# A change to a kernel

A Trainium2 kernel in Tile. Each change is traced through the code before it is run; then its result is given, and at the end why.

## The inputs

From the reference program:

~~~python
D_MODEL = 1024
BATCH = 1
SEQ = 512
DEPTH = 1
ATTN_HEAD_DIM = 64
ATTN_Q_HEADS = 16
ATTN_KV_HEADS = 2
ATTN_GROUP = ATTN_Q_HEADS // ATTN_KV_HEADS
ATTN_WIDTH = ATTN_Q_HEADS * ATTN_HEAD_DIM
ATTN_KV_WIDTH = ATTN_KV_HEADS * ATTN_HEAD_DIM
WINDOW = 128
ATTN_BLOCK = 128
HGRN_EXPAND = 128
HGRN_HEADS = D_MODEL // HGRN_EXPAND
HGRN_K = HGRN_EXPAND
HGRN_V = D_MODEL // HGRN_HEADS
HGRN_KEY_WIDTH = HGRN_HEADS * HGRN_K
HGRN_WIDTH = HGRN_HEADS * HGRN_V
CHUNK = 64
FFN_HIDDEN = -(-(8 * D_MODEL) // (3 * 256)) * 256
EPS = 1e-6
NEG_INF = -1e30
IN_SPLITS = (ATTN_WIDTH, ATTN_KV_WIDTH, ATTN_KV_WIDTH,
             HGRN_KEY_WIDTH, HGRN_KEY_WIDTH, HGRN_WIDTH, HGRN_WIDTH,
             D_MODEL, D_MODEL)
IN_WIDTH = sum(IN_SPLITS)
kernel_name = "hybrid_swa_sink_hgrn2_gated_block"
_drawn_inputs = setup_inputs
def setup_inputs(seed: int = 0) -> dict:
    key = jax.random.key(seed)
    ks = jax.random.split(key, 20)
    D, F = D_MODEL, FFN_HIDDEN
    nrm = lambda k, shape, fan_in: jax.random.normal(k, shape, jnp.float32) * fan_in ** -0.5
    gain = lambda k, shape: 1.0 + 0.05 * jax.random.normal(k, shape, jnp.float32)
    return {
        "x": jax.random.normal(ks[0], (BATCH, SEQ, D), jnp.float32),
        "norm_mix_g": gain(ks[1], (DEPTH, D)),
        "w_in": nrm(ks[2], (DEPTH, D, IN_WIDTH), D),
        "b_in": 0.01 * jax.random.normal(ks[3], (DEPTH, IN_WIDTH), jnp.float32),
        "attn_sinks": 0.5 * jax.random.normal(ks[4], (DEPTH, ATTN_Q_HEADS), jnp.float32),
        "hgrn_lb_logits": gain(ks[5], (DEPTH + 1, HGRN_KEY_WIDTH)),
        "hgrn_norm_g": gain(ks[6], (DEPTH, HGRN_WIDTH)),
        "w_branch_attn": nrm(ks[7], (DEPTH, ATTN_WIDTH, D), ATTN_WIDTH),
        "w_branch_hgrn": nrm(ks[8], (DEPTH, HGRN_WIDTH, D), HGRN_WIDTH),
        "w_out": nrm(ks[9], (DEPTH, D, D), D),
        "norm_ffn_g": gain(ks[10], (DEPTH, D)),
        "w_ffn_gate": nrm(ks[11], (DEPTH, D, F), D),
        "w_ffn_up": nrm(ks[12], (DEPTH, D, F), D),
        "w_ffn_down": nrm(ks[13], (DEPTH, F, D), F),
        "norm_final_g": gain(ks[14], (D,)),
    }
def setup_inputs(seed=0):
    import zlib
    import numpy as np
    out = dict(_drawn_inputs(seed))
    spreads = {}
    factors = {'b_in': 5.456, 'attn_sinks': 8.0, 'hgrn_lb_logits': 8.0, 'hgrn_norm_g': 3.5}
    for name, (base, spread) in spreads.items():
        noise = np.random.default_rng([zlib.crc32(name.encode()), seed]).standard_normal(out[name].shape)
        drawn = base * np.exp(spread * noise) if base else spread * noise
        out[name] = __import__('jax').numpy.asarray(drawn.astype(out[name].dtype))
    for name, factor in factors.items():
        out[name] = (out[name] * factor).astype(out[name].dtype)
    return out
~~~

## The kernel

This version passes the check below. Parts that the changes do not touch are left out, as marked.

~~~python
from contextlib import ExitStack, nullcontext
import concourse.bass as bass
import concourse.tile as tile
from concourse import mybir
from concourse._compat import with_exitstack
from concourse.masks import make_identity
F32 = mybir.dt.float32
F32R = mybir.dt.float32r
U32 = mybir.dt.uint32
AF = mybir.ActivationFunctionType
ALU = mybir.AluOpType
AX = mybir.AxisListType
P = 128
S = 512
NT = S // P
D = 1024
KD = D // P
HID = 2816
NF = HID // P
EPS = 1e-6
NEG = -1e30
C_K, C_V, C_HQ, C_HF, C_HI, C_HG, C_GA, C_GB = (
    1024, 1152, 1280, 2304, 3328, 4352, 5376, 6400)
NP = NF // 2
TAIL_P = 2
WARM = 28
AHEAD = 2
CST_PAD, TOP_PAD = 192, 480
class Weights:
    def __init__(self, nc, pool, units):
        self.nc, self.pool = nc, pool
        self.units = units
        self.raw = {}
        self.grans = []
        for u, (kind, *_rest) in enumerate(units):
            self.grans += [(u, kind, 0), (u, kind, 1)]
        self.ready = {}
        self.done = 0
        self.pos = 0
    def load(self, u):
        if u >= len(self.units) or u in self.raw:
            return
        kind, w, c0 = self.units[u]
        t = self.pool.tile([P, 2048], F32, tag="raw", bufs=2, name=f"raw{u}")
        if kind in ("r1", "r2"):
            self.nc.sync.dma_start(
                t.rearrange("p (f n) -> p f n", f=2),
                w[c0 * P:(c0 + 2) * P, :].rearrange("(f p) n -> p f n", p=P))
        elif kind == "n":
            k0, n0 = c0
            self.nc.sync.dma_start(
                t.rearrange("p (k n) -> p k n", k=4),
                w[k0 * P:(k0 + 4) * P, n0:n0 + 512].rearrange("(k p) n -> p k n", p=P))
        else:
            self.nc.sync.dma_start(
                t.rearrange("p (k n) -> p k n", k=KD),
                w[:, c0:c0 + 256].rearrange("(k p) n -> p k n", p=P))
        self.raw[u] = t
    def load_half(self, u, half):
        kind, w, c0 = self.units[u]
        if u not in self.raw:
            self.raw[u] = self.pool.tile([P, 2048], F32, tag="raw", bufs=2, name=f"raw{u}")
        self.nc.sync.dma_start(
            self.raw[u].rearrange("p (k n) -> p k n", k=KD)[:, :, half * P:half * P + P],
            w[:, c0 + half * P:c0 + half * P + P].rearrange("(k p) n -> p k n", p=P))
    def split(self, i, pool=None, bufs=3, high=None, low=None, low_after=None):
        u, kind, half = self.grans[i]
        self.load(u)
        if u:
            self.load(u + 1)
        nc, raw = self.nc, self.raw[u]
        if kind == "c":
            src = raw.rearrange("p (k n) -> p k n", k=KD)[:, :, half * P:(half + 1) * P]
            shape = dict(k=KD)
        else:
            n = 256 if kind == "k" else 512
            src = raw[:, half * 1024:(half + 1) * 1024].rearrange("p (k n) -> p k n", n=n)
            shape = dict(n=n)
        size = 1024
        if kind in ("r1", "r2"):
            self.sums(kind, half, raw)
            if kind == "r1" and not half:
                src, size = src[:, 0:1, :], 512
        pool = pool or self.pool
        h = pool.tile([P, 1024], F32R, tag="wh", bufs=bufs, name=f"wh{i}")
        l = pool.tile([P, 1024], F32R, tag="wl", bufs=bufs, name=f"wl{i}")
        hv = h[:, 0:size].rearrange("p (k n) -> p k n", **shape)
        lv = l[:, 0:size].rearrange("p (k n) -> p k n", **shape)
        if high is None:
            nc.scalar.activation(hv, src, AF.Copy)
        else:
            high.tensor_copy(hv, src)
        with low_after or nullcontext():
            (low or nc.vector).tensor_tensor(lv, src, hv.bitcast(F32), ALU.subtract)
        self.ready[i] = (hv, lv)
        self.done = i + 1
    def sums(self, kind, half, raw):
        b11, b12, b21, b22 = (raw[:, 512 * i:512 * i + 512] for i in range(4))
        add = lambda o, i0, i1: self.nc.vector.tensor_tensor(o, i0, i1, ALU.add)
        if kind == "r1":
            if not half:
                add(b11, b11, b12)
        elif not half:
            add(b12, b12, b22)
        else:
            add(b22, b11, b12)
            add(b21, b21, b22)
    def get(self, limit=None):
        i = self.pos
        self.pos += 1
        last = min(i + AHEAD, len(self.grans) - 1 if limit is None else limit)
        while self.done <= last:
            self.split(self.done)
        return self.ready.pop(i)
@with_exitstack
def block_kernel(ctx: ExitStack, tc: tile.TileContext, x, norm_mix_g, w_in, b_in,
                 attn_sinks, hgrn_lb_logits, hgrn_norm_g, w_branch_attn, w_branch_hgrn,
                 w_out, norm_ffn_g, w_ffn_gate, w_ffn_up, w_ffn_down, norm_final_g, out):
    nc = tc.nc
    dve, pool_e, pe = nc.vector, nc.gpsimd, nc.tensor
    tables = dict(last=None)
    def raw_ins(ins):
        return getattr(ins, "ins", ins)
    def act(out_, in_, func, **kw):
        if func not in (AF.Sigmoid, AF.Exp, AF.Ln):
            return nc.scalar.activation(out_, in_, func, **kw)
        if tables["last"] is None:
            ins = nc.scalar.activation(out_, in_, func, **kw)
        else:
            with tc.issue_after(tables["last"]):
                ins = nc.scalar.activation(out_, in_, func, **kw)
        tables["last"] = raw_ins(ins)
        return ins
    tt, stt = dve.tensor_tensor, dve.scalar_tensor_tensor
    x2, out2 = x[0], out[0]
    w_in, w_ba, w_bh, w_out = w_in[0], w_branch_attn[0], w_branch_hgrn[0], w_out[0]
    w_g, w_u, w_d = w_ffn_gate[0], w_ffn_up[0], w_ffn_down[0]
    def newpool(name, side, space=None):
        kw = dict(space=space) if space is not None else {}
        kw["reuse_waits"] = "tile"
        return tc.alloc_tile_pool(name=name, bufs=1, side=side, **kw)
    units = [("c", w_in, C_K), ("c", w_in, 0)]
    for p in range(1, 4):
        units += [("c", w_in, 256 * p), ("c", w_in, C_GA + 256 * (p - 1))]
    units += [("c", w_in, C_GA + 768)]
    for p in range(4):
        units += [("k", w_in, C_HI + 256 * p), ("c", w_in, C_HF + 256 * p),
                  ("c", w_in, C_HQ + 256 * p), ("c", w_in, C_HG + 256 * p)]
    for p in range(4):
        units += [("c", w_ba, 256 * p)]
    units += [("c", w_in, C_GB), ("c", w_in, C_GB + 256)]
    for p in range(4):
        units += [("c", w_bh, 256 * p)]
        if p < 2:
            units += [("c", w_in, C_GB + 512 + 256 * p)]
    units += [("n", w_out, (k0, n0)) for n0 in (0, 512) for k0 in (0, 4)]
    ffn = []
    for p in range(NP):
        ffn += [("g", p)] + ([("d", p - 1)] if 0 < p < NP - 1 else []) + [("u", p)]
    ffn += [("d", NP - 2), ("d", NP - 1)]
    for kind, p in ffn:
        units += [("r1", w_d, 2 * p) if kind == "d" else
                  ("c", w_g if kind == "g" else w_u, 256 * p)]
    units += [("r2", w_d, 2 * p) for p in range(NP)]
    cst = newpool("cst", "left")
    cst.tile([P, CST_PAD // 4], F32, name="pad")
    top = newpool("top", "right")
    top.tile([P, TOP_PAD // 4], F32, name="toppad")
    wpool = newpool("w", "left")
    upool = newpool("u", "left")
    W = Weights(nc, wpool, units)
    ident = cst.tile([P, P], F32, name="ident")
    make_identity(nc, ident)
    ones = cst.tile([P, P], F32, name="ones")
    dve.memset(ones, 1.0)
    neghalf = cst.tile([P, 16], F32, name="neghalf")
    dve.memset(neghalf, -0.5)
    low = cst.tile([P, P], F32, name="low")
    pool_e.affine_select(low, ones, pattern=[[-1, P]], compare_op=ALU.is_ge, fill=0.0,
                         base=0, channel_multiplier=1)
    up = cst.tile([P, P], F32, name="up")
    pool_e.affine_select(up, ones, pattern=[[1, P]], compare_op=ALU.is_ge, fill=0.0,
                         base=0, channel_multiplier=-1)
    low_m = low.bitcast(U32).unsqueeze(1).broadcast_to([P, NT, P])
    up_m = up.bitcast(U32).unsqueeze(1).broadcast_to([P, NT, P])
    uh = upool.tile([P, KD, S], F32R, name="uh")
    ul = upool.tile([P, KD, S], F32R, name="ul")
    hib = upool.tile([P, D], F32, name="hib")
    reset = upool.tile([P, S], F32, name="reset")
# ... lines 190 to 193 left out
    def ps1(shape, name):
        return psum.tile(shape, F32, tag="s1", bufs=3, name=name)
    def ps2(shape, name):
        return psum.tile(shape, F32, tag="s2", bufs=1, name=name)
    def psb(shape, name):
        return psum.tile(shape, F32, tag="big", bufs=3, name=name)
    xt = spool.tile([P, NT, D], F32, name="xt")
    rows = spool.tile([90, P], F32, name="rows")
    grow = spool.tile([8, P], F32, name="grow")
    def asrows(v):
        return v.rearrange("a (r c) -> (a r) c", c=P)
    def load_x(t):
        nc.sync.dma_start(xt[:, t, :], x2[t * P:(t + 1) * P, :])
    nc.scalar.dma_start(grow, asrows(norm_mix_g))
    load_x(0)
# ... lines 209 to 214 left out
    W.load_half(1, 1)
    nc.sync.dma_start(rows[0:58, :], asrows(b_in))
    nc.sync.dma_start(rows[58:66, :], asrows(norm_ffn_g))
    nc.sync.dma_start(rows[66:74, :], asrows(hgrn_norm_g))
    nc.sync.dma_start(rows[74:90, :], asrows(hgrn_lb_logits))
    sinks = cst.tile([P, 16], F32, name="sinks")
    nc.sync.dma_start(sinks, attn_sinks.broadcast_to([P, 16]))
    nc.sync.dma_start(hib, b_in[0:1, C_HI:C_HI + D].broadcast_to([P, D]))
    pg = psb([P, P], "pg")
    for _ in range(WARM):
        pe.transpose(pg, ident, ident)
    prm = cst.tile([P, 90], F32, name="prm")
    g_mix = cst.tile([P, 8], F32, name="g_mix")
    def rms_scale(dst, ssq, n, tmp):
        dve.tensor_scalar(tmp, ssq, 1.0 / n, EPS, ALU.mult, ALU.add)
        pool_e.tensor_tensor(dst, tmp, neghalf[:, 0:tmp.shape[-1]], ALU.pow)
    ssq = spool.tile([P, NT], F32, name="ssq")
    rstd = spool.tile([P, NT], F32, name="rstd")
    def normalize(t):
        junk = spool.tile([P, D], F32, tag="junk", bufs=2, name="junk")
        act(junk, xt[:, t, :], AF.Square, accum_out=ssq[:, t:t + 1])
        rms_scale(rstd[:, t:t + 1], ssq[:, t:t + 1], D, ssq[:, t:t + 1])
        return raw_ins(dve.tensor_scalar(xt[:, t, :], xt[:, t, :], rstd[:, t:t + 1], None,
                                         ALU.mult))
    def transposed(half):
        xs = [ps1([P, 2, 256], "xs") for _ in range(3)] + [ps2([P, 4, 256], "xs")]
        views = [xs[j % 4][:, j // 4, :] for j in range(KD)]
        for t2 in range(2):
            t = 2 * half + t2
            if half == 0:
                normalize(t)
            for j in range(KD):
                pe.transpose(views[j][:, t2 * P:t2 * P + P], xt[:, t, j * P:(j + 1) * P],
                             ident)
        return views, xs[3][:, 2, 0:90]
    def split_u(half, views):
        hs = slice(half * 256, half * 256 + 256)
        for j in range(KD):
            ins = act(uh[:, j, hs], views[j], AF.Copy, scale=g_mix[:, j:j + 1])
            ins2 = stt(ul[:, j, hs], views[j], g_mix[:, j:j + 1], uh.bitcast(F32)[:, j, hs],
                ALU.mult, ALU.subtract)
        return raw_ins(ins), raw_ins(ins2)
    def project_half(ps, w, half):
        (wh, wl), hs = w, slice(half * 256, half * 256 + 256)
        for k in range(KD):
            pe.matmul(ps[:, hs], wh[:, k, :], uh[:, k, hs], start=k == 0, stop=False)
            pe.matmul(ps[:, hs], wh[:, k, :], ul[:, k, hs], start=False, stop=False)
        for k in range(KD):
            pe.matmul(ps[:, hs], wl[:, k, :], uh[:, k, hs], start=False, stop=k == KD - 1)
    pe.transpose(pg[:, 0:8], grow, ident[0:8, 0:8])
    copied = raw_ins(act(g_mix, pg[:, 0:8], AF.Copy))
    views, _ = transposed(0)
    W.split(0)
    with tc.issue_after(copied):
        W.split(1, low=pool_e)
    after_h, after_l = split_u(0, views)
    with tc.issue_after(after_h):
        for t in (2, 3):
            scaled_x = normalize(t)
    views, pp = transposed(1)
    psk, psv0 = psb([P, S], "ps_k"), psb([P, S], "ps_v")
    w0, w1 = W.get(limit=1), W.get(limit=1)
    project_half(psk, w0, 0)
    project_half(psv0, w1, 0)
    split_u(1, views)
    pe.transpose(pp, rows, ident[0:90, 0:90])
    dve.tensor_copy(prm, pp)
    with tc.issue_after(after_l):
        W.split(2, high=dve, low_after=tc.issue_after(scaled_x))
    w2 = W.get(limit=2)
    psq0 = ps1([P, S], "ps_q0")
    project_half(psq0, w2, 0)
    project_half(psk, w0, 1)
    project_half(psv0, w1, 1)
    project_half(psq0, w2, 1)
    g_ffn, g_hn, lg0, lg1 = prm[:, 58:66], prm[:, 66:74], prm[:, 74:82], prm[:, 82:90]
    sink8 = cst.tile([P, 16], F32, name="sink8")
    dve.tensor_scalar(sink8, sinks, 8.0, None, ALU.mult)
    spool.release()
    gpool = newpool("gates", "left")
    ypool = newpool("y", "right")
    h0 = newpool("h0", "right")
    h1 = newpool("h1", "right")
    ap = newpool("attn", "right")
    m1 = gpool.tile([P, KD, S], F32, name="m1")
    yh = ypool.tile([P, KD, S], F32R, tag="h", name="yh")
    yl = ypool.tile([P, KD, S], F32R, tag="l", name="yl")
    lb = cst.tile([P, 8], F32, name="lb")
    omlb = cst.tile([P, 8], F32, name="omlb")
    nhfb = cst.tile([P, 8], F32, name="nhfb")
    def lower_bounds():
        lmx = h1.tile([P, 8], F32, name="lmx")
        le = h1.tile([P, 16], F32, name="le")
        lsum = h1.tile([P, 8], F32, name="lsum")
        tt(lmx, lg0, lg1, ALU.max)
        tt(le[:, 0:8], lg0, lmx, ALU.subtract)
        tt(le[:, 8:16], lg1, lmx, ALU.subtract)
        act(le, le, AF.Exp)
        tt(lsum, le[:, 0:8], le[:, 8:16], ALU.add)
        dve.reciprocal(lsum, lsum)
        tt(lb, le[:, 0:8], lsum, ALU.mult)
        dve.tensor_scalar(omlb, lb, -1.0, 1.0, ALU.mult, ALU.add)
        dve.tensor_scalar(nhfb, prm[:, C_HF // P:C_HF // P + 8], -1.0, None, ALU.mult)
    def bias(col):
        return prm[:, col // P:col // P + 1]
    def mm3(ps, wh, wl, ah, al):
        for k in range(KD):
            pe.matmul(ps, wh[:, k, :], ah[:, k, :], start=k == 0, stop=False)
            pe.matmul(ps, wh[:, k, :], al[:, k, :], start=False, stop=False)
            pe.matmul(ps, wl[:, k, :], ah[:, k, :], start=False, stop=k == KD - 1)
            if k in (2, 5):
                yield
    def mm3n(ps, ah, al, t, wh, wl, k0, first, last, nk=4):
        ts = slice(t * P, (t + 1) * P)
        for k in range(nk):
            pe.matmul(ps, ah[:, k0 + k, ts], wh[:, k, :], start=first and k == 0, stop=False)
            pe.matmul(ps, ah[:, k0 + k, ts], wl[:, k, :], start=False, stop=False)
            pe.matmul(ps, al[:, k0 + k, ts], wh[:, k, :], start=False,
                      stop=last and k == nk - 1)
    def project(evac, ah=uh, al=ul):
        wh, wl = W.get()
        ps = psb([P, S], "ps_big")
        yield from mm3(ps, wh, wl, ah, al)
        evac(ps)
        yield
    khh = [ap.tile([P, S], F32R, name=f"khh{g}") for g in range(2)]
    kll = [ap.tile([P, S], F32R, name=f"kll{g}") for g in range(2)]
    vhl = [ap.tile([P, NT, P], F32R, name=f"vhl{g}") for g in range(2)]
# ... lines 343 to 345 left out
        for half in range(2):
            hs = slice(half * 64, half * 64 + 64)
            act(khh[g][hs], psk[gs], AF.Identity, bias=bk[gs])
        for half in range(2):
            stt(kll[g][half * 64:half * 64 + 64], psk[gs], bk[gs], khh[g].bitcast(F32)[gs],
                ALU.add, ALU.subtract)
    vT = ap.tile([P, 2, S], F32, tag="yq", bufs=1, name="vT")[:, 0, :]
    act(vT, psv0, AF.Identity, bias=bias(C_V))
    def values():
        psv = ps1([P, NT, P], "psv")
        for n in range(NT):
            pe.transpose(psv[:, n, :], vT[:, n * P:(n + 1) * P], ident)
        for g in range(2):
            gs = slice(g * 64, g * 64 + 64)
            act(vhl[g][:, :, 0:64], psv[:, :, gs], AF.Copy)
            tt(vhl[g][:, :, 64:128], psv[:, :, gs], vhl[g].bitcast(F32)[:, :, 0:64],
               ALU.subtract)
    qsts = {}
    def evac_q(c):
        def go(ps):
            bq = bias(c)
            for par in range(2):
                q = ap.tile([P, S], F32R, tag="q", bufs=8, name="qst")
                rs = slice(par * 64, par * 64 + 64)
                ot = slice(64 - par * 64, 128 - par * 64)
                act(q[rs], ps[rs], AF.Identity, bias=bq[rs])
                stt(q[ot], ps[rs], bq[rs], q.bitcast(F32)[rs], ALU.add, ALU.subtract)
                qsts[c // 64 + par] = q
        return go
    def evac_ga(j):
        def go(ps):
            act(m1[:, j, :], ps, AF.Identity, bias=bias(C_GA + P * j))
        return go
    yqs, sts, terms_of = {}, {}, {}
    def scores(i, n):
# ... lines 381 to 391 left out
        st = ap.tile([P, 4, 129], F32, tag="S", bufs=2, name="st")
# ... lines 393 to 398 left out
        mx = ap.tile([P, 4], F32, tag="mx", bufs=2, name="mx")
        dve.tensor_reduce(mx, st, AX.X, ALU.max)
        dve.tensor_scalar(mx, mx, -0.125, None, ALU.mult)
        sm = ap.tile([P, 4], F32, tag="sm", bufs=2, name="sm")
# ... lines 403 to 409 left out
    def probs(i, n):
# ... lines 411 to 414 left out
        ph = ap.tile([P, 4, P], F32R, tag="ph", bufs=2, name="ph")
        pl = ap.tile([P, 4, P], F32R, tag="pl", bufs=2, name="pl")
# ... lines 417 to 420 left out
        else:
            cur, prev = [], []
            for nm, src in (("h", ph), ("l", pl)):
                c = ap.tile([P, 4, P], F32R, tag="c" + nm, bufs=1, name="c" + nm)
# ... lines 425 to 427 left out
                v = ap.tile([P, 4, P], F32R, tag="v" + nm, bufs=1, name="v" + nm)
# ... lines 429 to 435 left out
    def outputs(i, n):
        g = i // 2
        ns = slice(n * P, (n + 1) * P)
        if n == 0:
            yqs[i] = ap.tile([P, 2, S], F32, tag="yq", bufs=1, name="yq")
# ... lines 441 to 445 left out
        lo = ap.tile([64, 4, P], F32, tag="lo", bufs=1, name="lo")
# ... lines 447 to 455 left out
    def open_hgrn():
        ap.release()
        pools["o"] = newpool("o", "left")
        pools["h"] = newpool("h2", "right")
        pools["of"] = pools["o"].tile([P, KD, S], F32, name="of")
        pools["aT"] = [pools["h"].tile([P, NT, P], F32, name=f"aT{i}") for i in range(2)]
        for a in pools["aT"]:
            pool_e.memset(a, 0.0)
    def v8(z):
        return z.rearrange("p (n c) -> p n c", c=64)
    def v42(z):
        return z.rearrange("p (s two c) -> p s two c", two=2, c=64)
    hd_state = [dict() for _ in range(8)]
    vals = {}
    def T(tag, shape=(P, S), bufs=1, pool=None):
        return (pool or pools["h"]).tile(list(shape), F32, tag=tag, bufs=bufs, name=tag)
    def evac_f(hd):
        def go(ps):
            z = hd_state[hd]
            z["sn"], z["lf"] = T("sn", bufs=2, pool=h0), T("lf", bufs=4, pool=h1)
            act(z["lf"], ps, AF.Sigmoid, bias=bias(C_HF + P * hd))
            act(z["sn"], ps, AF.Sigmoid, bias=nhfb[:, hd:hd + 1], scale=-1.0)
            dve.tensor_scalar(z["lf"], z["lf"], omlb[:, hd:hd + 1], lb[:, hd:hd + 1],
                              ALU.mult, ALU.add)
        return go
    def evac_hq(hd):
        def go(ps):
            q = hd_state[hd]["q"] = T("q", bufs=2, pool=h0)
            bq = bias(C_HQ + P * hd)
            act(q, ps, AF.Sigmoid, bias=bq)
            stt(q, ps, bq, q, ALU.add, ALU.mult)
        return go
    def evac_hg(hd):
        def go(ps):
            sg = hd_state[hd]["sg"] = T("sg", bufs=4)
            act(sg, ps, AF.Sigmoid, bias=bias(C_HG + P * hd))
            act(m1[:, hd, :], m1[:, hd, :], AF.Sigmoid)
        return go
# ... lines 494 to 506 left out
    def hgrn_log(hd):
        z = hd_state[hd]
        act(z["lf"], z["lf"], AF.Ln)
    def hgrn_prep(hd):
# ... lines 511 to 524 left out
        EB = b
# ... lines 526 to 535 left out
        KS, QS = e, EB
# ... lines 537 to 544 left out
    def hgrn_intra(hd):
# ... lines 546 to 555 left out
        A = pools["aT"][hd % 2]
# ... lines 557 to 562 left out
    def hgrn_keys(hd):
        z = hd_state[hd]
        pk = ps1([P, 3, P], "pk")
        for s in range(3):
            pe.transpose(pk[:, s, :], z["KS"][:, s * P:(s + 1) * P], ident)
        kT = z["kT"] = T("kT", (P, 3, P))
        act(kT, pk, AF.Copy)
    def hgrn_states(hd):
        z = hd_state[hd]
        vs = z["v"] = vals[hd // 2][:, :, (hd % 2) * P:(hd % 2) * P + P]
        pu = ps1([P, 3, P], "pu")
        for s in range(3):
            pe.matmul(pu[:, s, :], z["kT"][:, s, :], vs[:, s, :], start=True, stop=True)
        st = z["st"] = T("st", (P, 3, P))
        dve.tensor_copy(st[:, 0, :], pu[:, 0, :])
        for s in (1, 2):
            stt(st[:, s, :], st[:, s - 1, :], z["dec2"][:, s:s + 1], pu[:, s, :],
                ALU.mult, ALU.add)
    def hgrn_outputs(hd):
        z = hd_state[hd]
        A = pools["aT"][hd % 2]
# ... lines 584 to 595 left out
    def hgrn_gate(hd):
        z = hd_state[hd]
        pt = ps1([P, NT, P], "pot")
        for s in range(NT):
            pe.transpose(pt[:, s, :], z["sq"][:, s, :], ident)
        stt(pools["of"][:, hd, :], pt.rearrange("p s c -> p (s c)"), g_hn[:, hd:hd + 1],
            z["sg"], ALU.mult, ALU.mult)
    def evac_ya(j):
        def go(ps):
            tt(m1[:, j, :], ps, m1[:, j, :], ALU.mult)
        return go
    def stream():
# ... lines 608 to 617 left out
        for p in range(4):
            yield from values_hgrn(p)
            for ev in (evac_f, evac_hq, evac_hg):
                for a in range(2):
                    yield from project(ev(2 * p + a))
        for j in range(KD):
            yield from project(evac_ya(j), yh, yl)
    beside = {}
    def at(slot, f, *args):
        beside.setdefault(slot, []).append((f, args))
    at(0, values)
    at(3, lower_bounds)
# ... lines 630 to 645 left out
    slot = 0
    for _ in stream():
        for f, args in beside.pop(slot, ()):
            f(*args)
        slot += 1
    for s in sorted(beside):
        for f, args in beside[s]:
            f(*args)
    pools["h"].release()
    h1.release()
    h0.release()
    mp = newpool("m", "right")
    ohlp = newpool("ohl", "right")
    oh = ohlp.tile([P, KD, S], F32R, name="oh")
    ol = ohlp.tile([P, KD, S], F32R, name="ol")
    for j in range(KD):
        act(oh[:, j, :], pools["of"][:, j, :], AF.Copy)
        tt(ol[:, j, :], pools["of"][:, j, :], oh.bitcast(F32)[:, j, :], ALU.subtract)
    def run(gen):
        for _ in gen:
            pass
    mh = ypool.tile([P, KD, S], F32R, tag="h", name="mh")
    ml = ypool.tile([P, KD, S], F32R, tag="l", name="ml")
    sgs = {}
    def evac_gb(j):
        def go(ps):
            sgs[j] = mp.tile([P, S], F32, tag="sg", bufs=4, name="sgm")
            act(sgs[j], ps, AF.Sigmoid, bias=bias(C_GB + P * j))
        return go
    def evac_yb(j):
        def go(ps):
            t = mp.tile([P, S], F32, tag="mt", bufs=2, name="mt")
            tt(t, ps, sgs[j], ALU.mult)
            tt(t, t, m1[:, j, :], ALU.add)
            act(mh[:, j, :], t, AF.Copy)
            tt(ml[:, j, :], t, mh.bitcast(F32)[:, j, :], ALU.subtract)
        return go
    for j in range(4):
        run(project(evac_gb(j)))
    for j in range(KD):
        run(project(evac_yb(j), oh, ol))
        if j % 2 and j < 4:
            for a in range(2):
                run(project(evac_gb(j + 3 + a)))
# ... lines 690 to 693 left out
    upool.release()
    hpool = newpool("hn", "left")
    u2pool = newpool("u2", "left")
    rp = newpool("r", "right")
    hn = hpool.tile([P, NT, D], F32, name="hn")
    for t in range(NT):
        nc.sync.dma_start(hn[:, t, :], x2[t * P:(t + 1) * P, :])
    u2h = u2pool.tile([P, KD, S], F32R, name="u2h")
    R = u2pool.tile([P, S], F32, name="R")
    u2l = u2pool.tile([P, KD, S], F32R, name="u2l")
    sq2 = rp.tile([P, NT, 2], F32, name="sq2")
    for c in range(2):
        cs = slice(512 * c, 512 * c + 512)
        if c:
            last2 = ps2([P, 2, S], "ps_o2")
            pss = [ps1([P, S], "ps_o"), ps1([P, S], "ps_o"), last2[:, 0, :], last2[:, 1, :]]
        else:
            pss = [psb([P, S], "ps_o") for _ in range(3)] + [ps1([P, S], "ps_o")]
        for g in range(2):
            wh, wl = W.get()
            for t in range(NT):
                mm3n(pss[t], mh, ml, t, wh, wl, 2 * g, g == 0, False, 2)
        w2, w3 = W.get(), W.get()
        for t in range(NT):
            mm3n(pss[t], mh, ml, t, *w2, 4, False, False, 2)
            mm3n(pss[t], mh, ml, t, *w3, 6, False, True, 2)
        if c:
            px = [ps1([P, S], "px") for _ in range(3)] + [psb([P, S], "px")]
        else:
            px = [psb([P, S], "px") for _ in range(3)] + [ps1([P, S], "px")]
        for t in range(NT):
            tt(hn[:, t, cs], pss[t], hn[:, t, cs], ALU.add)
            for jj in range(4):
                j = 4 * c + jj
                pe.transpose(px[jj][:, t * P:(t + 1) * P], hn[:, t, j * P:(j + 1) * P], ident)
            jk = rp.tile([P, S], F32, tag="jk", bufs=2, name="jk")
            act(jk, hn[:, t, cs], AF.Square, accum_out=sq2[:, t, c:c + 1])
        for jj in range(4):
            j = 4 * c + jj
            act(u2h[:, j, :], px[jj], AF.Copy, scale=g_ffn[:, j:j + 1])
            stt(u2l[:, j, :], px[jj], g_ffn[:, j:j + 1], u2h.bitcast(F32)[:, j, :],
                ALU.mult, ALU.subtract)
    sq = rp.tile([P, NT], F32, name="sq2s")
    dve.tensor_reduce(sq, sq2, AX.X, ALU.add)
    rstd2 = u2pool.tile([P, NT], F32, name="rstd2")
    rms_scale(rstd2, sq, D, sq)
# ... lines 740 to 743 left out
    def psg(name):
        return psum.tile([P, S], F32, tag="g", bufs=2, name=name)
    zpool = newpool("z", "right")
    fp = newpool("f", "right")
    zh = zpool.tile([P, NP, 4, 256], F32R, name="zh")
    zl = zpool.tile([P, NP, 4, 256], F32R, name="zl")
    bc = psg("ps_bc")
    rounds1 = {n: [psum.tile([P, S], F32, name=f"{n}_{i}") for i in range(2)]
               for n in ("n1y1", "a12b21", "n4b22")}
    stream_end = len(W.grans) - 1 - 2 * TAIL_P
    def row_scale():
        diag = fp.tile([P, NT, P], F32, tag="zg", bufs=2, name="diag")
        for t in range(NT):
            dve.tensor_scalar(diag[:, t, :], ident, rstd2[:, t:t + 1], None, ALU.mult)
        pe.matmul(bc, ones, diag.rearrange("p t c -> p (t c)"), start=True, stop=True)
        dve.tensor_copy(R, bc)
    def fproject(then=None):
        wh, wl = W.get(limit=stream_end)
        ps = psg("ps_f")
        run(mm3(ps, wh, wl, u2h, u2l))
        if then:
            then()
        return ps
    forms1, gates_of, z8s = {}, {}, {}
    def gate(p):
        gates_of[p] = []
        for a in range(2):
            zg = fp.tile([P, S], F32, tag="zg", bufs=2, name="zg")
            tt(zg, fproject(row_scale if p == 0 and a == 0 else None), R, ALU.mult)
            sg = fp.tile([P, S], F32, tag="sg", bufs=1, name="sgf")
            act(sg, zg, AF.Sigmoid)
            pool_e.tensor_tensor(zg, zg, sg, ALU.mult)
            pool_e.tensor_tensor(zg, zg, R, ALU.mult)
            gates_of[p].append(zg)
    def halves(v):
        return v.rearrange("p (a c) -> p a c", a=2)
    def up_(p):
        z8 = fp.tile([P, 8, 256], F32, tag="z8", bufs=1, name="z8")
        n1, n4, a12, a11, s2, s3, a22, a21 = (z8[:, i, :] for i in range(8))
        for a in range(2):
            dst = z8.rearrange("p (a b) c -> p a b c", a=2)[:, :, 3 - a, :]
            tt(dst, halves(fproject()), halves(gates_of[p][a]), ALU.mult)
            if not a:
                tt(s3, a21, a11, ALU.subtract)
        tt(n1, a21, a22, ALU.subtract)
        tt(s2, a11, n1, ALU.subtract)
        tt(n4, a12, s2, ALU.subtract)
        h1 = fp.tile([P, 3, 256], F32R, tag="h1", bufs=2, name="f1h")
        l1 = fp.tile([P, 3, 256], F32R, tag="l1", bufs=2, name="f1l")
        for h, l, src in ((h1, l1, z8[:, 0:3, :]), (zh[:, p], zl[:, p], z8[:, 3:7, :])):
            act(h, src, AF.Copy)
            tt(l, src, h.bitcast(F32), ALU.subtract)
        forms1[p] = h1, l1
    def product(ps, ah, al, wh, wl, first, last):
        for i in range(2):
            ts = slice(i * P, (i + 1) * P)
            for n, (x, w) in enumerate(((ah, wh), (ah, wl), (al, wh))):
                pe.matmul(ps[i], x[:, ts], w, start=first and n == 0, stop=last and n == 2)
    def round1(p):
        h, l = forms1.pop(p)
        for names in (("n1y1",), ("a12b21", "n4b22")):
            wh, wl = W.get(limit=stream_end)
            for b, n in enumerate(names):
                f = dict(n1y1=0, n4b22=1, a12b21=2)[n]
                product(rounds1[n], h[:, f], l[:, f], wh[:, b], wl[:, b],
                        p == 0, p == NP - 1)
    for kind, p in ffn:
        dict(g=gate, u=up_, d=round1)[kind](p)
    fp.release()
    u2pool.release()
    wd = newpool("wd", "left")
    dp = newpool("d", "right")
    gfin = dp.tile([P, D], F32, name="gfin")
    nc.sync.dma_start(gfin, norm_final_g.unsqueeze(0).broadcast_to([P, D]))
    sides = (slice(0, S), slice(S, D))
    for n, places in (("n1y1", ((0, 1), (2, 1))), ("a12b21", ((0, 0),)),
                      ("n4b22", ((0, 1),))):
        for i in range(2):
            ev = dp.tile([P, S], F32, tag="ev", bufs=6, name="ev")
            act(ev, rounds1[n][i], AF.Copy)
            for t, side in places:
                dst = hn[:, t + i, sides[side]]
                pool_e.tensor_tensor(dst, dst, ev, ALU.add)
    psum.release()
    psum = newpool("psd", "left", bass.MemoryType.PSUM)
    acc = {n: [psum.tile([P, S], F32, name=f"{n}_{i}") for i in range(2)]
           for n in ("a11b11", "s3y3", "s2y2", "a22y4")}
    form = dict(a11b11=0, s2y2=1, s3y3=2, a22y4=3)
    for p in range(NP - TAIL_P):
        for names in (("a11b11", "s3y3"), ("a22y4", "s2y2")):
            wh, wl = W.get(limit=stream_end)
            for b, n in sorted(enumerate(names), key=lambda v: v[1] == "a22y4"):
                product(acc[n], zh[:, p, form[n]], zl[:, p, form[n]], wh[:, b], wl[:, b],
                        p == 0, False)
    for g in range(2 * TAIL_P):
        W.split(stream_end + 1 + g, wd, 2 * TAIL_P)
    def tail(n, i):
        for p in range(NP - TAIL_P, NP):
            g = stream_end + 1 + 2 * (p - NP + TAIL_P) + (n in ("s2y2", "a22y4"))
            wh, wl = W.ready[g]
            b = int(n in ("s3y3", "s2y2"))
            ts = slice(i * P, (i + 1) * P)
            ah, al = zh[:, p, form[n], ts], zl[:, p, form[n], ts]
            for m, (x, w) in enumerate(((ah, wh), (ah, wl), (al, wh))):
                pe.matmul(acc[n][i], x, w[:, b], start=False, stop=p == NP - 1 and m == 2)
        return acc[n][i]
    jks = {}
    def start_row(t):
        s2 = dp.tile([P, 5], F32, tag="s2", bufs=4, name="s2d")
        dve.memset(s2[:, 4:5], EPS)
        jks[t] = s2
    def square(t, c):
        jk = dp.tile([P, 256], F32, tag="jk", bufs=2, name="jkd")
        act(jk, hn[:, t, 256 * c:256 * c + 256], AF.Square, scale=1.0 / 32.0,
            accum_out=jks[t][:, c:c + 1])
    def add_side(t, side, src):
        for c in (2 * side, 2 * side + 1):
            cs = slice(c * 256, c * 256 + 256)
            o = (c % 2) * 256
            tt(hn[:, t, cs], src[:, o:o + 256], hn[:, t, cs], ALU.add)
            square(t, c)
    def finish_row(t, late):
        y = hn[:, t, :]
        early, l0 = sides[1 - late], late * S
        ls, rest = slice(l0, l0 + 256), slice(l0 + 256, l0 + S)
        for hs in (early, ls):
            pool_e.tensor_tensor(y[:, hs], y[:, hs], gfin[:, hs], ALU.mult)
        s1 = dp.tile([P, 1], F32, tag="s1", bufs=4, name="s1d")
        dve.tensor_reduce(s1, jks[t], AX.X, ALU.add)
        r1 = dp.tile([P, 1], F32, tag="r1", bufs=4, name="r1d")
        pool_e.tensor_tensor(r1, s1, neghalf[:, 0:1], ALU.pow)
        act(y[:, early], y[:, early], AF.Copy, scale=r1)
        dve.tensor_scalar(y[:, ls], y[:, ls], r1, None, ALU.mult)
        stt(y[:, rest], y[:, rest], r1, gfin[:, rest], ALU.mult, ALU.mult)
        for q, hs in ((nc.scalar, early), (nc.sync, sides[late])):
            q.dma_start(out2[t * P:(t + 1) * P, hs], y[:, hs])
    vs = []
    for i in range(2):
        p1 = tail("a11b11", i)
        start_row(i)
        v = dp.tile([P, S], F32, tag="v", bufs=2, name="v")
        act(v, p1, AF.Copy)
        add_side(i, 0, p1)
        vs.append(v)
    for i in range(2):
        tt(vs[i], tail("s2y2", i), vs[i], ALU.subtract)
        add_side(i, 1, vs[i])
        finish_row(i, 1)
    for i in range(2):
        t = 2 + i
        tt(vs[i], tail("s3y3", i), vs[i], ALU.add)
        start_row(t)
        add_side(t, 1, vs[i])
        tt(hn[:, t, 0:S], hn[:, t, 0:S], vs[i], ALU.subtract)
    for i in range(2):
        add_side(2 + i, 0, tail("a22y4", i))
        finish_row(2 + i, 0)
    for pl in (dp, zpool, top):
        pl.release()
    for pl in (wd, hpool, wpool, cst):
        pl.release()
    psum.release()
_INS = ["x", "norm_mix_g", "w_in", "b_in", "attn_sinks", "hgrn_lb_logits", "hgrn_norm_g",
        "w_branch_attn", "w_branch_hgrn", "w_out", "norm_ffn_g", "w_ffn_gate", "w_ffn_up",
        "w_ffn_down", "norm_final_g"]
_OUTS = [((1, 512, 1024), "float32")]
def kernel(**inputs):
# ... lines 911 to 914 left out
    from concourse.bass_utils import run_bass_kernel_spmd as _run
    nc = _bacc.Bacc("TRN2", target_bir_lowering=False, num_devices=1)
    arrays, args = {}, []
    for name in _INS:
        a = _np.ascontiguousarray(inputs[name])
        arrays[f"in_{name}_dram"] = a
        args.append(nc.dram_tensor(f"in_{name}_dram", a.shape, _mybir.dt.from_np(a.dtype),
                                   kind="ExternalInput").ap())
    for i, (shape, dtype) in enumerate(_OUTS):
        dt = _mybir.dt.from_np(_np.dtype(dtype))
        args.append(nc.dram_tensor(f"out_{i}_dram", shape, dt, kind="ExternalOutput").ap())
    with _tile.TileContext(nc, schedule_with_timeline_sim=True) as tc:
        block_kernel(tc, *args)
    r = _run(nc, [arrays], core_ids=[0])
    return r.results[0]["out_0_dram"]
~~~

## The check

Each version is built for the chip and then run in the instruction-level simulator with its race detector on. The run must end, and the outputs must be finite and agree with the reference within bounds. A version can fail by a data race, a semaphore race, a deadlock, NaN or inf, wrong values, a read of memory that it has not written, or a refusal by the build. The simulator fills memory that was never written with NaN and refuses most reads of bytes that still belong to an earlier tile. Tile gives a tile its slot at its first write; tiles of one tag take their slots in the order in which the code first writes them, while other ready work may be reordered; a deadlock over slots is found when the kernel is built. The race detector takes semaphore waits and drains, with what follows from them, as order. Queue order serves between TensorE's matmuls and transposes, except in the row-tile case below; on another engine it does not order a compute instruction's write after an earlier compute instruction's read, whatever the distance. It also counts as data races, when nothing orders them, two engines on one PSUM bank and 32-partition quadrant, reads included; two matmuls from different row tiles of one tiling mode into one bank and quadrant; and two Pool instructions in which different Q7 cores both read or both write the same 16 partitions, the cores being counted from each operand's start partition. A wait on an engine's compute instruction covers its earlier compute instructions. Most reads of SBUF or PSUM bytes last written under another tensor's name are refused, padding included.

## Change 1, to the kernel above

~~~diff
--- before.py
+++ after.py
@@ -22,7 +22,7 @@
 C_K, C_V, C_HQ, C_HF, C_HI, C_HG, C_GA, C_GB = (
     1024, 1152, 1280, 2304, 3328, 4352, 5376, 6400)
 NP = NF // 2
-TAIL_P = 2
+TAIL_P = 3
 WARM = 28
 AHEAD = 2
 CST_PAD, TOP_PAD = 192, 480
@@ -80,7 +80,7 @@
         if kind in ("r1", "r2"):
             self.sums(kind, half, raw)
             if kind == "r1" and not half:
-                src, size = src[:, 0:1, :], 512
+                src, size = src[:, 1:2, :], 512
         pool = pool or self.pool
         h = pool.tile([P, 1024], F32R, tag="wh", bufs=bufs, name=f"wh{i}")
         l = pool.tile([P, 1024], F32R, tag="wl", bufs=bufs, name=f"wl{i}")
@@ -97,9 +97,9 @@
     def sums(self, kind, half, raw):
         b11, b12, b21, b22 = (raw[:, 512 * i:512 * i + 512] for i in range(4))
         add = lambda o, i0, i1: self.nc.vector.tensor_tensor(o, i0, i1, ALU.add)
-        if kind == "r1":
+        if kind == "r2":
             if not half:
-                add(b11, b11, b12)
+                add(b12, b11, b12)
         elif not half:
             add(b12, b12, b22)
         else:
@@ -156,12 +156,14 @@
     units += [("n", w_out, (k0, n0)) for n0 in (0, 512) for k0 in (0, 4)]
     ffn = []
     for p in range(NP):
-        ffn += [("g", p)] + ([("d", p - 1)] if 0 < p < NP - 1 else []) + [("u", p)]
-    ffn += [("d", NP - 2), ("d", NP - 1)]
+        ffn += [("g", p)] + ([("d", p - 1)] if p else []) + [("u", p)]
+    ffn += [("d", NP - 1)]
     for kind, p in ffn:
         units += [("r1", w_d, 2 * p) if kind == "d" else
                   ("c", w_g if kind == "g" else w_u, 256 * p)]
     units += [("r2", w_d, 2 * p) for p in range(NP)]
+    tail_order = [(u, half) for half in range(2)
+                  for u in range(len(units) - TAIL_P, len(units))]
     cst = newpool("cst", "left")
     cst.tile([P, CST_PAD // 4], F32, name="pad")
     top = newpool("top", "right")
@@ -169,6 +171,7 @@
     wpool = newpool("w", "left")
     upool = newpool("u", "left")
     W = Weights(nc, wpool, units)
+    W.grans[-2 * TAIL_P:] = [(u, "r2", half) for u, half in tail_order]
     ident = cst.tile([P, P], F32, name="ident")
     make_identity(nc, ident)
     ones = cst.tile([P, P], F32, name="ones")
@@ -747,9 +750,9 @@
     fp = newpool("f", "right")
     zh = zpool.tile([P, NP, 4, 256], F32R, name="zh")
     zl = zpool.tile([P, NP, 4, 256], F32R, name="zl")
-    bc = psg("ps_bc")
     rounds1 = {n: [psum.tile([P, S], F32, name=f"{n}_{i}") for i in range(2)]
-               for n in ("n1y1", "a12b21", "n4b22")}
+               for n in ("s3y3", "a22y4", "s2y2")}
+    bc = rounds1["s2y2"][1]
     stream_end = len(W.grans) - 1 - 2 * TAIL_P
     def row_scale():
         diag = fp.tile([P, NT, P], F32, tag="zg", bufs=2, name="diag")
@@ -779,21 +782,32 @@
         return v.rearrange("p (a c) -> p a c", a=2)
     def up_(p):
         z8 = fp.tile([P, 8, 256], F32, tag="z8", bufs=1, name="z8")
-        n1, n4, a12, a11, s2, s3, a22, a21 = (z8[:, i, :] for i in range(8))
-        for a in range(2):
-            dst = z8.rearrange("p (a b) c -> p a b c", a=2)[:, :, 3 - a, :]
-            tt(dst, halves(fproject()), halves(gates_of[p][a]), ALU.mult)
-            if not a:
-                tt(s3, a21, a11, ALU.subtract)
-        tt(n1, a21, a22, ALU.subtract)
-        tt(s2, a11, n1, ALU.subtract)
-        tt(n4, a12, s2, ALU.subtract)
-        h1 = fp.tile([P, 3, 256], F32R, tag="h1", bufs=2, name="f1h")
-        l1 = fp.tile([P, 3, 256], F32R, tag="l1", bufs=2, name="f1l")
-        for h, l, src in ((h1, l1, z8[:, 0:3, :]), (zh[:, p], zl[:, p], z8[:, 3:7, :])):
+        a12, n1, n4, a11, a22, s2, s3, a21 = (z8[:, i, :] for i in range(8))
+        h1 = fp.tile([P, 3, 256], F32R, tag="h1", bufs=1, name="f1h")
+        l1 = fp.tile([P, 3, 256], F32R, tag="l1", bufs=1, name="f1l")
+        forms1[p] = h1, l1
+        def split(h, l, src):
             act(h, src, AF.Copy)
             tt(l, src, h.bitcast(F32), ALU.subtract)
-        forms1[p] = h1, l1
+        def place(a):
+            dst = z8.rearrange("p (a b) c -> p a b c", a=2)[:, :, 0 if a else 3, :]
+            tt(dst, halves(fproject()), halves(gates_of[p][a]), ALU.mult)
+        place(0)
+        tt(s3, a21, a11, ALU.subtract)
+        if p < NP - 1:
+            place(1)
+            tt(n1, a21, a22, ALU.subtract)
+            tt(s2, a11, n1, ALU.subtract)
+            split(h1, l1, z8[:, 4:7, :])
+        else:
+            split(h1[:, 2], l1[:, 2], s3)
+            place(1)
+            split(h1[:, 0], l1[:, 0], a22)
+            tt(n1, a21, a22, ALU.subtract)
+            tt(s2, a11, n1, ALU.subtract)
+            split(h1[:, 1], l1[:, 1], s2)
+        tt(n4, a12, s2, ALU.subtract)
+        split(zh[:, p], zl[:, p], z8[:, 0:4, :])
     def product(ps, ah, al, wh, wl, first, last):
         for i in range(2):
             ts = slice(i * P, (i + 1) * P)
@@ -801,10 +815,10 @@
                 pe.matmul(ps[i], x[:, ts], w, start=first and n == 0, stop=last and n == 2)
     def round1(p):
         h, l = forms1.pop(p)
-        for names in (("n1y1",), ("a12b21", "n4b22")):
+        for names in (("s3y3",), ("a22y4", "s2y2")):
             wh, wl = W.get(limit=stream_end)
             for b, n in enumerate(names):
-                f = dict(n1y1=0, n4b22=1, a12b21=2)[n]
+                f = dict(a22y4=0, s2y2=1, s3y3=2)[n]
                 product(rounds1[n], h[:, f], l[:, f], wh[:, b], wl[:, b],
                         p == 0, p == NP - 1)
     for kind, p in ffn:
@@ -816,36 +830,48 @@
     gfin = dp.tile([P, D], F32, name="gfin")
     nc.sync.dma_start(gfin, norm_final_g.unsqueeze(0).broadcast_to([P, D]))
     sides = (slice(0, S), slice(S, D))
-    for n, places in (("n1y1", ((0, 1), (2, 1))), ("a12b21", ((0, 0),)),
-                      ("n4b22", ((0, 1),))):
-        for i in range(2):
-            ev = dp.tile([P, S], F32, tag="ev", bufs=6, name="ev")
-            act(ev, rounds1[n][i], AF.Copy)
-            for t, side in places:
-                dst = hn[:, t + i, sides[side]]
-                pool_e.tensor_tensor(dst, dst, ev, ALU.add)
+    def onto(t, side, src, op=ALU.add):
+        dst = hn[:, t, sides[side]]
+        tt(dst, dst, src, op)
+    evs = []
+    for i in range(2):
+        ev = dp.tile([P, S], F32, tag="ev", bufs=2, name="ev")
+        act(ev, rounds1["s3y3"][i], AF.Copy)
+        evs.append(ev)
+    for i in range(2):
+        onto(2 + i, 0, rounds1["a22y4"][i])
+    for i in range(2):
+        onto(i, 1, rounds1["s2y2"][i])
+        tt(evs[i], rounds1["s2y2"][i], evs[i], ALU.add)
+    for i in range(2):
+        onto(2 + i, 1, evs[i])
+        onto(2 + i, 0, evs[i], ALU.subtract)
     psum.release()
     psum = newpool("psd", "left", bass.MemoryType.PSUM)
     acc = {n: [psum.tile([P, S], F32, name=f"{n}_{i}") for i in range(2)]
-           for n in ("a11b11", "s3y3", "s2y2", "a22y4")}
-    form = dict(a11b11=0, s2y2=1, s3y3=2, a22y4=3)
+           for n in ("a11b11", "n1y1", "a12b21", "n4b22")}
+    form = dict(a12b21=0, n1y1=1, n4b22=2, a11b11=3)
     for p in range(NP - TAIL_P):
-        for names in (("a11b11", "s3y3"), ("a22y4", "s2y2")):
+        for names in (("a11b11", "n1y1"), ("a12b21", "n4b22")):
             wh, wl = W.get(limit=stream_end)
-            for b, n in sorted(enumerate(names), key=lambda v: v[1] == "a22y4"):
+            for b, n in enumerate(names):
                 product(acc[n], zh[:, p, form[n]], zl[:, p, form[n]], wh[:, b], wl[:, b],
                         p == 0, False)
     for g in range(2 * TAIL_P):
         W.split(stream_end + 1 + g, wd, 2 * TAIL_P)
+    order = dict(last=None)
     def tail(n, i):
-        for p in range(NP - TAIL_P, NP):
-            g = stream_end + 1 + 2 * (p - NP + TAIL_P) + (n in ("s2y2", "a22y4"))
-            wh, wl = W.ready[g]
-            b = int(n in ("s3y3", "s2y2"))
-            ts = slice(i * P, (i + 1) * P)
-            ah, al = zh[:, p, form[n], ts], zl[:, p, form[n], ts]
-            for m, (x, w) in enumerate(((ah, wh), (ah, wl), (al, wh))):
-                pe.matmul(acc[n][i], x, w[:, b], start=False, stop=p == NP - 1 and m == 2)
+        with tc.issue_after(order["last"]) if order["last"] else nullcontext():
+            for p in range(NP - TAIL_P, NP):
+                g = stream_end + 1 + p - NP + TAIL_P + TAIL_P * (n in ("a12b21", "n4b22"))
+                wh, wl = W.ready[g]
+                b = int(n in ("n1y1", "n4b22"))
+                ts = slice(i * P, (i + 1) * P)
+                ah, al = zh[:, p, form[n], ts], zl[:, p, form[n], ts]
+                for m, (x, w) in enumerate(((ah, wh), (ah, wl), (al, wh))):
+                    ins = pe.matmul(acc[n][i], x, w[:, b], start=False,
+                                    stop=p == NP - 1 and m == 2)
+        order["last"] = raw_ins(ins)
         return acc[n][i]
     jks = {}
     def start_row(t):
@@ -877,27 +903,28 @@
         stt(y[:, rest], y[:, rest], r1, gfin[:, rest], ALU.mult, ALU.mult)
         for q, hs in ((nc.scalar, early), (nc.sync, sides[late])):
             q.dma_start(out2[t * P:(t + 1) * P, hs], y[:, hs])
-    vs = []
     for i in range(2):
         p1 = tail("a11b11", i)
         start_row(i)
-        v = dp.tile([P, S], F32, tag="v", bufs=2, name="v")
+        start_row(2 + i)
+        v = dp.tile([P, S], F32, tag="ev", bufs=2, name="v")
         act(v, p1, AF.Copy)
-        add_side(i, 0, p1)
-        vs.append(v)
+        onto(2 + i, 1, p1, ALU.subtract)
+        onto(i, 1, p1, ALU.subtract)
+        onto(i, 0, p1)
+        y = hn[:, 2 + i, 0:S]
+        pool_e.tensor_tensor(y, y, v, ALU.add)
+        for c in range(2):
+            square(2 + i, c)
     for i in range(2):
-        tt(vs[i], tail("s2y2", i), vs[i], ALU.subtract)
-        add_side(i, 1, vs[i])
+        w1 = tail("n1y1", i)
+        add_side(2 + i, 1, w1)
+        onto(i, 1, w1)
+        finish_row(2 + i, 1)
+    for i in range(2):
+        add_side(i, 0, tail("a12b21", i))
+        add_side(i, 1, tail("n4b22", i))
         finish_row(i, 1)
-    for i in range(2):
-        t = 2 + i
-        tt(vs[i], tail("s3y3", i), vs[i], ALU.add)
-        start_row(t)
-        add_side(t, 1, vs[i])
-        tt(hn[:, t, 0:S], hn[:, t, 0:S], vs[i], ALU.subtract)
-    for i in range(2):
-        add_side(2 + i, 0, tail("a22y4", i))
-        finish_row(2 + i, 0)
     for pl in (dp, zpool, top):
         pl.release()
     for pl in (wd, hpool, wpool, cst):
~~~

### Trace

1. Hunks in order.
 - `TAIL_P = 3`: tail units 2 to 3; wd slots (`2 * TAIL_P`) 4 to 6 for each of tags wh and wl; `stream_end` drops by two.
 - `split` and `sums`: which 512-column block is used, and which sums belong to r1 and r2.
 - `ffn`: the place of the ("d", 9) unit.
 - `tail_order` and `W.grans[-2 * TAIL_P:]`: the order of the last six granules, reading tag raw (bufs=2).
 - `bc`: moves into `rounds1["s2y2"][1]`; `rounds1` gets new names.
 - `up_`, `round1`: z8 layout, h1/l1 with bufs=1.
 - Evacuation after round 1: DVE `onto`, ev bufs 2; `acc` and `form` renamed.
 - `tail`: an `issue_after` chain and a new granule index.
 - Final rows: v shares tag ev; new order of additions.

2. Weight sums. raw holds b11, b12, b21, b22 of 512 columns each. For r1, half 0 runs `add(b12, b12, b22)`, giving b12+b22, and `src[:, 1:2, :]` of the two 512-blocks picks it: y3. Half 1 runs `add(b22, b11, b12)`, giving b11+b12+b22 (y2), then `add(b21, b21, b22)`, giving y4. For r2, half 0 runs `add(b12, b11, b12)`: y1 beside b11. Half 1 does nothing, so b21 and b22 are raw. The names ("s3y3",), ("a22y4","s2y2"), ("a11b11","n1y1"), ("a12b21","n4b22") match these blocks.

3. z8 layout. Indices: a12 0, n1 1, n4 2, a11 3, a22 4, s2 5, s3 6, a21 7. In the two-by-four view, `3` for a=0 reaches 3 and 7 (a11, a21); `0` for a=1 reaches 0 and 4 (a12, a22). `z8[:, 4:7]` is a22, s2, s3, matching 0, 1, 2 in `round1`; `z8[:, 0:4]` is a12, n1, n4, a11, matching `form`. n4 is written by `tt(n4, a12, s2, ...)` before the last split reads it. The p=10 branch fills h1 slots 2, 0 and 1 piecewise. Every element is written before its read.

4. Is h1 with bufs=1 a slot cycle? The order is g0, u0, g1, d0, u1, g2, d1, u2, ..., g10, d9, u10, d10. Each d(p-1) comes before u(p), so the earlier tile's last reader precedes the next first write. `units` is built from the same list, so W.get order follows. No cycle here.

5. PSUM: tag g has 2 banks and `rounds1` has 6, 8 in all. bc is written by the ones matmul and copied by `dve.tensor_copy(R, bc)`. Round 1 of p=0 later begins that tile with start=True; Tile orders the write after the read of the same tile. The second PSUM pool has 8 accumulators, each a bank of its own, begun at p=0.

6. Algebra of the rows. c11 = a11b11 + a12b21: `onto(i, 0, p1)` and `add_side(i, 0, ...)`. c12 = s2y2 + n1y1 + n4b22 − a11b11: all four appear. c21 = a22y4 − (s3y3+s2y2) + a11b11, the last through v on Pool. c22 = s3y3 + s2y2 − a11b11 + n1y1. These equal the sums the old code formed. Columns 0 to 3 of each s2 tile are filled by four `square` calls and column 4 by the memset, before `finish_row`. Values close on paper.

7. Space at the tail, per partition: zh and zl 2 × 45,056 = 90,112; hn 16,384; wpool raw 16,384 plus wh/wl 24,576; wd 6 × 2 × 4,096 = 49,152; dp gfin 4,096, ev 4,096, jk 2,048, small tiles about 384; printed cst about 2,944; toppad 480. The sum is about 210,656 against 212,992 (the Trainium skill's SBUF page gives about 208 KiB usable). wd grew by 16,384 while the ev/v tags shrank by 12,288, net 4,096. Lines 740 to 743 and other left-out lines may hold releases or constants, so this is an estimate; the printed lines fit.

8. Granule order in the tail. Let the last units be A, B, C. `tail_order` iterates half outside and unit inside: (A,0), (B,0), (C,0), (A,1), (B,1), (C,1). The index in `tail`, `stream_end + 1 + p - 8 + 3 * (...)`, gives offsets 0, 1, 2 for half 0 and 3, 4, 5 for half 1, which agrees. So the right data would be read if all splits could run.

9. Who holds raw meanwhile? `self.pool.tile([P, 2048], F32, tag="raw", bufs=2, ...)` gives two slots. Trips of `for g in range(2 * TAIL_P)`:
 - g=0: (A,0); load(A), if not already done by the lookahead, then load(B). Slots: A, B.
 - g=1: (B,0); `self.load(u + 1)` writes raw C by DMA. C needs a slot.
 - g=2: (C,0); reads raw C, writes wh/wl of granule C0.
 - g=3: (A,1); `self.load(u)` returns since A is in `self.raw`; it reads the old raw A, columns 1024 to 2047.
 - g=4: (B,1) reads the old raw B. g=5: (C,1).
A slot is released after all of its tile's accessors. A's last reader is g=3 and B's is g=4. Neither slot is free before g=3 has run.

10. Can g=3 run ahead of g=2? Its sources are ready: raw A has landed, and wd has six slots for wh, so no wd slot needs to be awaited. But wh(A,1) and wh(C,0) are both in wd under tag "wh", and tiles of one tag are first written in code order. So wh(A,1) may be first written only after wh(C,0). The first write of wh(C,0) is `nc.scalar.activation(hv, src, AF.Copy)`, which reads raw C; raw C waits for raw A or raw B to be released; those wait for (A,1) or (B,1). The cycle is raw C → release of A → activation (A,1) → wh(C,0) first written → raw C. Tag wl repeats it.

11. Would it close with two tail units? (A,0), (B,0), (A,1), (B,1) need only A and B, two slots, so the order would be harmless there; three units exceed the two raw slots. No hunk changes `bufs=2` on raw. Does an earlier unit's release help? Units before A are split in both halves before g=0, so their slots are exactly those that A and B take. Nothing else frees a slot.

12. Remaining places. The `issue_after` chain goes forward in tail order: a11b11, n1y1, then a12b21 and n4b22 alternating; it makes no cycle by itself. v under tag ev takes a slot after the `onto` reads of that ev, all earlier in code. The Pool additions use SBUF operands only, hn and v. Two engines read p1 (ScalarE and DVE); Tile serializes same-bank accesses.

13. Weighing. Algebra, layout, PSUM and estimated space close. The one fault found is the slot cycle over the two raw slots in the tail, which does not depend on timing: raw C can never get a slot under the ordering of tag wh. Such a cycle is met while the kernel is being built, before any value is computed. The forecast is a deadlock; the doubt left is whether the scheduler would let wh(A,1) pass wh(C,0), which the ordering within a tag excludes.

Verdict before the run: it deadlocks (chance of passing: 8 in 100).

### Result

The version deadlocked.

~~~text
DeadlockException: Deadlock detected!
Tile raw84_7033 (needed by I-7034, InstDMACopy from kernel.py::46) is waiting for a slot of tag 'raw' of pool 'w' (bufs=2); all of that tag's slots are held by raw82_6967, raw83_7026.
If the tiles on a line above must be live at the same time, raise bufs= for their tag or give some of them another tag.
  line 953, in kernel: with _tile.TileContext(nc, schedule_with_timeline_sim=True) as tc:
~~~

## Trying a fix

Steps 9 and 10 found this fault: raw82, raw83 and raw84 are their A, B and C, and I-7034 is C's load. Finishing both halves of A first frees its slot before C's load; B and C stay half-major. A third raw buffer would exceed step 7's space.

~~~diff
--- before.py
+++ after.py
@@ -163,6 +163,7 @@
                   ("c", w_g if kind == "g" else w_u, 256 * p)]
     units += [("r2", w_d, 2 * p) for p in range(NP)]
-    tail_order = [(u, half) for half in range(2)
-                  for u in range(len(units) - TAIL_P, len(units))]
+    tail_u = len(units) - TAIL_P
+    tail_order = [(tail_u, 0), (tail_u, 1)]
+    tail_order += [(u, half) for half in range(2) for u in range(tail_u + 1, len(units))]
     cst = newpool("cst", "left")
     cst.tile([P, CST_PAD // 4], F32, name="pad")
@@ -864,5 +865,6 @@
         with tc.issue_after(order["last"]) if order["last"] else nullcontext():
             for p in range(NP - TAIL_P, NP):
-                g = stream_end + 1 + p - NP + TAIL_P + TAIL_P * (n in ("a12b21", "n4b22"))
+                half = int(n in ("a12b21", "n4b22"))
+                g = stream_end + 1 + tail_order.index((len(units) - NP + p, half))
                 wh, wl = W.ready[g]
                 b = int(n in ("n1y1", "n4b22"))
~~~

The order becomes A0, A1, B0, C0, B1, C1. The load of C is first called at B0, after both splits of A, and then only B and C are live, within two slots. The lookup gives offsets 0, 2, 3 for half 0 and 1, 4, 5 for half 1. No space is added. The risk left is a second fault in the new row order or the left-out lines, which the deadlock would have hidden; the printed algebra closes. Chance of passing: 87 in 100.

The patched version passed the check.

The pass bears out that splitting both halves of A before raw C is loaded breaks the cycle; the third raw buffer was ruled out only on step 7's estimate, and the patched version was not run on a chip. The patch cures the fault. It gives up part of the order sought: A's second half now precedes the first halves of B and C. With `TAIL_P = 4`, three units would be half-major again.

## Why change 1 failed

The deciding rule is Tile's: tiles of one tag are first written in code order, so no second half in `wd` can pass an earlier first half to free its raw slot. The message shows only the slots; the edge through `wh` follows from the code. Before the change, `grans` kept each unit's halves adjacent, so a unit was finished before the load after next.

On a chip. The build stops while the instructions are being ordered, so no program exists and nothing reaches a chip.

The trace in hindsight. Steps 9 to 11 decided it, and they hold. Step 7's sum recounts to 210,656 bytes, but it rests on left-out lines for releases, as it says. The result settles step 13's doubt whether the scheduler would let (A,1) pass (C,0): the build stopped. The patched version adds no tile and keeps the row algebra and z8 layout of steps 3 and 6, so its pass closes the doubts about values and space. No second fault showed.

To carry over. When a change reorders the consumption of loaded tiles so that the parts of one tile are used apart, count how many loaded tiles are live before the first one's last reader, and compare that with the tag's `bufs`, remembering that tiles of the output tag are first written in code order.
